# A change to a kernel

A Trainium2 kernel in Tile for eight cores. Each change is traced through the code before it is run; then its result is given, and at the end why.

## The inputs

From the reference program:

~~~python
D_MODEL = 1024
BATCH = 1
SEQ = 2048
DEPTH = 1
GRID_W = 64
CTX_LEN = 256
N_MIXERS = 2
N_A_LAYERS = (DEPTH + N_MIXERS - 1) // N_MIXERS
N_B_LAYERS = DEPTH // N_MIXERS
EPS = 1e-6
HG_EXPAND = 128
HG_HEADS = D_MODEL // HG_EXPAND
HG_DK = HG_EXPAND
HG_DV = D_MODEL // HG_HEADS
HG_F = HG_HEADS * HG_DK
CHUNK = 64
D_RNN = D_MODEL
LRU_BLOCKS = 4
LRU_BW = D_RNN // LRU_BLOCKS
LRU_CONV_W = 4
LRU_C = 8.0
D_FF = 2816
FFN_CONV_W = 3
kernel_name = "hybrid_hgrn2_rglru_convffn_prefix_dit"
_drawn_inputs = setup_float32
def setup_float32(seed: int = 0) -> dict:
    key = jax.random.key(0)
    ks = iter(jax.random.split(key, 32))
    nrm = lambda shape, s: jax.random.normal(next(ks), shape, jnp.float32) * s
    D = D_MODEL
    a0 = jax.random.uniform(next(ks), (N_B_LAYERS, 2, D_RNN), jnp.float32, 0.9, 0.999)
    sig = a0 ** (1.0 / LRU_C)
    lam = jnp.log(sig) - jnp.log1p(-sig)
    return {
        "x": nrm((BATCH, SEQ, D), 1.0),
        "c": nrm((BATCH, D), 1.0),
        "ctx": nrm((BATCH, CTX_LEN, D), 1.0),
        "c_ctx": nrm((D,), 1.0),
        "w_ada": nrm((DEPTH, D, 6 * D), D ** -0.5),
        "b_ada": nrm((DEPTH, 6 * D), 0.02),
        "norm_g": 1.0 + nrm((DEPTH, 2, D), 0.02),
        "hg_w_in": nrm((N_A_LAYERS, D, 5 * D), D ** -0.5),
        "hg_lb_logits": nrm((N_A_LAYERS + 1, 2, HG_F), 0.1),
        "hg_gnorm": 1.0 + nrm((N_A_LAYERS, HG_DV), 0.02),
        "hg_w_out": nrm((N_A_LAYERS, D, D), D ** -0.5),
        "lru_w_in": nrm((N_B_LAYERS, D, 2 * D_RNN), D ** -0.5),
        "lru_conv_w": nrm((N_B_LAYERS, LRU_CONV_W, D_RNN), LRU_CONV_W ** -0.5),
        "lru_conv_b": nrm((N_B_LAYERS, D_RNN), 0.02),
        "lru_wa": nrm((N_B_LAYERS, 2, LRU_BLOCKS, LRU_BW, LRU_BW), LRU_BW ** -0.5),
        "lru_ba": nrm((N_B_LAYERS, 2, D_RNN), 0.02),
        "lru_wx": nrm((N_B_LAYERS, 2, LRU_BLOCKS, LRU_BW, LRU_BW), LRU_BW ** -0.5),
        "lru_bx": nrm((N_B_LAYERS, 2, D_RNN), 0.02),
        "lru_lambda": lam,
        "lru_w_out": nrm((N_B_LAYERS, D_RNN, D), D_RNN ** -0.5),
        "ffn_w_up": nrm((DEPTH, D, 2 * D_FF), D ** -0.5),
        "ffn_conv_w": nrm((DEPTH, FFN_CONV_W, 2 * D_FF), FFN_CONV_W ** -0.5),
        "ffn_conv_b": nrm((DEPTH, 2 * D_FF), 0.02),
        "ffn_w_down": nrm((DEPTH, D_FF, D), D_FF ** -0.5),
        "final_g": 1.0 + nrm((D,), 0.02),
    }
def setup_float32(seed=0):
    import zlib
    import numpy as np
    out = dict(_drawn_inputs(seed))
    spreads = {}
    factors = {'ctx': 8.0,
     'c_ctx': 6.804,
     'norm_g': 3.368,
     'hg_lb_logits': 8.0,
     'hg_gnorm': 4.748,
     'ffn_conv_b': 5.261,
     'final_g': 2.82}
    for name, (base, spread) in spreads.items():
        noise = np.random.default_rng([zlib.crc32(name.encode()), seed]).standard_normal(out[name].shape)
        drawn = base * np.exp(spread * noise) if base else spread * noise
        out[name] = __import__('jax').numpy.asarray(drawn.astype(out[name].dtype))
    for name, factor in factors.items():
        out[name] = (out[name] * factor).astype(out[name].dtype)
    return out
def setup_inputs():
    return {k: jnp.asarray(v).astype(jnp.bfloat16) for k, v in setup_float32(0).items()}
~~~

## The kernel

This version passes the check below. Parts that the changes do not touch are left out, as marked.

~~~python
import numpy as np
from contextlib import ExitStack
from concourse import mybir
import concourse.bass as bass
from concourse.libnrt import PhysicalAddress, get_dma_mask_from_physical
from concourse.replica_groups import logical_to_physical_core_id
from concourse.masks import make_identity
AF = mybir.ActivationFunctionType
ALU = mybir.AluOpType
F32 = mybir.dt.float32
BF = mybir.dt.bfloat16
U16 = mybir.dt.uint16
D = 1024
KT = 8
NB = 4
C = 64
FF = 2816
NF = 22
EPS = 1e-6
GROUPS = [list(range(8))]
O_WOUT = 0
O_Q0 = 16384
O_OSRC = 40960
O_XT = 49280
O_HB = 53440
O_HC = 78016
O_WIN = 90304
O_Q1 = 53440
O_Q2 = 78016
O_ST = 100544
O_Q3 = 100544
O_WDN = 121024
O_TMP = 159424
O_WADA = 188448
O_H2 = 166080
O_AV = 170240
O_LAT = 181504
O_CT = 189696
FG = [(0, 6), (6, 6), (12, 5), (17, 5)]
BO = (0, -1, 1, 2, 3)
LNEXP = "natural_log_exp_and_others"
def input_shard_spec():
    return {}
def kernel(tc, ins, outs):
    nc = tc.nc
    pe, act, dve, pool, sp = nc.tensor, nc.scalar, nc.vector, nc.gpsimd, nc.sync
    out = outs[0]
    es = ExitStack()
    with es:
        def spool(name, bufs=1, **kw):
            return es.enter_context(tc.sbuf_pool(name=name, bufs=bufs, **kw))
        pid = sp.partition_id()
        cst = spool("cst")
        mp = spool("main")
        class Reg:
            def __init__(self, base):
                self.o = base
            def tile(self, shape, dt, name):
                n = 1
                for q in shape[1:]:
                    n *= q
                n *= 2 if dt in (BF, U16) else 4
                n = (n + 31) // 32 * 32
                t = mp.tile(shape, dt, name=name, offset=self.o, bufs=1, tag=name)
                self.o += n
                return t
        class Rot:
            def __init__(self, base, specs, bufs=2):
                self.m, self.nb = {}, {}
                for nm, nb, *bf in specs:
                    self.m[nm] = (base, nb)
                    self.nb[nm] = bf[0] if bf else bufs
                    base += nb * self.nb[nm]
                self.end = base
            def tile(self, shape, dt, name, tag=None):
                o, nb = self.m[tag or name]
                return mp.tile(shape, dt, name=name, offset=o, bufs=self.nb[tag or name],
                               tag="rot_" + (tag or name))
        ident = cst.tile([128, 128], BF, name="ident")
        make_identity(nc, ident[:])
        ones = cst.tile([128, 128], BF, name="ones")
        pool.memset(ones[:], 1.0)
        epst = cst.tile([128, 1], F32, name="epst")
        pool.memset(epst[:], EPS)
        half = cst.tile([128, 1], F32, name="half")
        pool.memset(half[:], -0.5)
        DDPOOL = True
        apid = act.partition_id()
        ep = Reg(O_TMP)
        epw = Reg(O_WADA)
        eq = Reg(O_Q0)
        wr = Reg(O_WIN)
        xt = ep.tile([128, 2, D], BF, name="xt")
        xv = ins["x"][0].rearrange("(j r t) d -> j r t d", j=NB, r=8)
        for j in range(NB):
            sp.dma_start(out=xt[(j % 2) * 64:(j % 2) * 64 + 64, j // 2, :],
                         in_=xv[j, bass.ds(pid, 1), :, :].rearrange("o t d -> (o t) d"))
        vc = cst.tile([16, 128], BF, name="vc")
        act.dma_start(out=vc[0:8, :], in_=ins["c"].rearrange("o (k p) -> (o k) p", p=128))
        act.dma_start(out=vc[8:16, :], in_=ins["c_ctx"].rearrange("(k p) -> k p", p=128))
        wada = epw.tile([128, KT, 256], BF, name="wada")
        wadb = epw.tile([128, KT, 512], BF, name="wadb")
        wada_v = ins["w_ada"][0].rearrange("(k p) n -> p k n", p=128)
        act.dma_start(out=wada[:], in_=wada_v[:, :, bass.ds(apid * 256, 256)])
        ct = ep.tile([32, D], BF, name="ct")
        sp.dma_start(out=ct[:], in_=ins["ctx"][0].rearrange("(r t) d -> r t d", r=8)[bass.ds(pid, 1), :, :]
                     .rearrange("o t d -> (o t) d"))
        win = wr.tile([128, KT, 5, 128], BF, name="win")
        win_v = ins["hg_w_in"][0].rearrange("(k p) (s h n) -> s p k h n", p=128, s=5, h=8)
        def load_win(s):
            return sp.dma_start(out=win[:, :, s, :],
                                in_=win_v[s][:, :, bass.ds(pid, 1), :].rearrange("p k o n -> p k (o n)"))
        load_win(1)
        load_win(2)
        v1 = cst.tile([80, 128], BF, name="v1")
# ... lines 116 to 120 left out
        sp.dma_start(out=v1[64:68, :], in_=lbv[bass.ds(pid, 1), :, :].rearrange("o a p -> (o a) p"))
        ps_es = ExitStack()
        pp = ps_es.enter_context(tc.psum_pool(name="pp", bufs=1))
        def after(dmas, inst):
            for d_ in dmas:
                tc.add_manual_dep(d_.ins, inst.ins.name,
                                  mybir.DependencyInfo(mybir.DependencyClass.Sync, mybir.DependencyReason.DATA),
                                  reason="order of the loads")
        act.preload_act_table_set(LNEXP)
        cps = pp.tile([128, 16], BF, name="cps", tag="tp", bufs=1)
        pe.transpose(cps[:], vc[:], ident[0:16, 0:16])
        cf = cst.tile([128, 16], F32, name="cf")
        dve.tensor_copy(out=cf[:], in_=cps[:])
        ce = cst.tile([128, 16], F32, name="ce")
# ... lines 135 to 137 left out
        csil = cst.tile([128, 16], BF, name="csil")
        dve.tensor_tensor(out=csil[:], in0=cf[:], in1=ce[:], op=ALU.mult)
        cs_v = csil[:].rearrange("p (s k) -> p k s", s=2)
        sq = ep.tile([128, D], BF, name="sq")
        sq2 = ep.tile([128, D], BF, name="sq2")
        ss = cst.tile([128, 3], F32, name="ss")
        rs = cst.tile([128, 3], F32, name="rs")
        xs = ep.tile([128, 2, D], BF, name="xs")
        cs = ep.tile([32, D], BF, name="cs")
        hs = ep.tile([128, NB, KT, C], BF, name="hs")
        hcs = ep.tile([128, KT, 32], BF, name="hcs")
        def norm_col(i, n):
            act.activation(out=rs[0:n, i:i + 1], in_=ss[0:n, i:i + 1], func=AF.Ln, scale=1.0 / D, bias=epst[0:n, :])
            act.activation(out=rs[0:n, i:i + 1], in_=rs[0:n, i:i + 1], func=AF.Exp, scale=-0.5)
        for i in range(2):
# ... lines 153 to 159 left out
            t = pp.tile([128, KT, 128], BF, name=f"xps{i}", tag="xp", bufs=1)
# ... lines 161 to 168 left out
        cxps = pp.tile([128, KT, 32], BF, name="cxps", tag="xp", bufs=1)
# ... lines 170 to 172 left out
        vps = pp.tile([128, 80], BF, name="vps", tag="tp", bufs=1)
        pe.transpose(vps[:, 0:69], v1[0:69, :], ident[0:69, 0:69])
        vec = cst.tile([128, 80], F32, name="vec")
        dve.tensor_copy(out=vec[:, 0:69], in_=vps[:, 0:69])
        gainv = vec[:, 68:69]
        msend = cst.tile([128, 6, 2], F32, name="msend")
        mrec1 = cst.tile([128, 8, 2, 2], F32, name="mrec1")
        mrec2 = cst.tile([128, 8, 4, 2], F32, name="mrec2")
        mps = pp.tile([128, 6, 2], F32, name="mps", tag="pj", bufs=4)
# ... lines 182 to 191 left out
        hb = [hp.tile([128, KT, 8, C], BF, name=f"hb{j}") for j in range(3)]
        hc = hp.tile([128, KT, 8, 32], BF, name="hc")
        hb.append(hp.tile([128, KT, 8, C], BF, name="hb3"))
# ... lines 195 to 202 left out
        shb = cst.tile([128, 2, KT], BF, name="shb")
        a1 = cst.tile([128, 2, KT], F32, name="a1")
# ... lines 205 to 209 left out
        after([load_win(s) for s in (0, 4)], a1i)
        after([sp.dma_start(out=wadb[:], in_=wada_v[:, :, bass.ds(pid * 512 + 2048, 512)])], a1i)
        xl = eq.tile([128, 2, D], BF, name="xl")
        sp.dma_start(out=xl[:], in_=ins["x"][0].rearrange("(r i p) d -> r p i d", r=8, p=128)[bass.ds(pid, 1)]
                     .rearrange("o p i d -> p (o i) d"))
        xh = eq.tile([2, D], BF, name="xh")
        sp.dma_start(out=xh[0:1, :], in_=ins["x"][0][bass.ds((pid * 256 + 2047) % 2048, 1), :])
        sp.dma_start(out=xh[1:2, :], in_=ins["x"][0][bass.ds((pid * 256 + 256) % 2048, 1), :])
        hmt = np.ones((8, 128, 2), np.float32)
        hmt[0, :, 0] = 0.0
        hmt[7, :, 1] = 0.0
        hmd = nc.inline_tensor(hmt, name="halo_mask")
        hm = cst.tile([128, 2], F32, name="hm")
        after([sp.dma_start(out=hm[:], in_=hmd[bass.ds(pid, 1), :, :].rearrange("o p t -> p (o t)"))], a1i)
        cw = cst.tile([88, 2, 128], BF, name="cw")
        cwv = ins["ffn_conv_w"][0].rearrange("t (m p) -> t m p", p=128)
        after([sp.dma_start(out=cw[0:44, 0, :], in_=cwv[0])], a1i)
        after([sp.dma_start(out=cw[44:88, 0, :], in_=cwv[1])], a1i)
        after([sp.dma_start(out=cw[0:44, 1, :], in_=cwv[2])], a1i)
        after([sp.dma_start(out=cw[44:88, 1, :], in_=ins["ffn_conv_b"][0].rearrange("(m p) -> m p", p=128))], a1i)
        fgb = cst.tile([128, D], BF, name="fgb")
        after([sp.dma_start(out=fgb[:], in_=ins["final_g"][:].partition_broadcast(128))], a1i)
        wout = Reg(O_WOUT).tile([128, KT, D], BF, name="wout")
        wout_v = ins["hg_w_out"][0].rearrange("(k p) n -> p k n", p=128)
        wup_v = ins["ffn_w_up"][0].rearrange("(k p) (s n) -> p s k n", p=128, s=2)
        wupq = [Reg(o).tile([128, 2, KT, n * 128], BF, name=f"wup{i}") for i, (o, (f0, n)) in
                enumerate(zip((O_Q0, O_Q1, O_Q2, O_Q3), FG))]
        wdn = Reg(O_WDN).tile([128, NF, D], BF, name="wdn")
        wdn_v = ins["ffn_w_down"][0].rearrange("(k p) n -> p k n", p=128)
        def load_up(i):
            f0, n = FG[i]
            r = []
            for s_ in range(2):
                for k in range(0, KT, 4):
                    r.append(sp.dma_start(out=wupq[i][:, s_, k:k + 4, :], in_=wup_v[:, s_, k:k + 4, f0 * 128:(f0 + n) * 128]))
            return r
        lm = cst.tile([128, 8], F32, name="lm")
# ... lines 247 to 251 left out
        lb = cst.tile([128, 2], F32, name="lb")
        omlb = cst.tile([128, 2], F32, name="omlb")
        nomlb = cst.tile([128, 2], F32, name="nomlb")
# ... lines 255 to 259 left out
        scm = Reg(O_OSRC + 6144).tile([128, 512], BF, name="scm")
        pool.memset(scm[:], 1.0)
        pool.memset(scm[:].rearrange("p (c t) -> p c t", t=C)[:, :, 0:1], 0.0)
        msk = []
        for d in range(2):
            mt = cst.tile([128, 4, 128], BF, name=f"msk{d}")
            pool.memset(mt[:], 1.0)
            for hf in range(2):
                blk = mt[hf * 64:hf * 64 + 64, :, :]
                own = blk[:, :, hf * 64:hf * 64 + 64]
                oth = blk[:, :, (1 - hf) * 64:(1 - hf) * 64 + 64]
                pool.memset(oth, 0.0)
                if d == 0:
                    pool.affine_select(out=own, in_=own, pattern=[[0, 4], [1, 64]], compare_op=ALU.is_ge,
                                       fill=0.0, base=0, channel_multiplier=-1)
                else:
                    pool.affine_select(out=own, in_=own, pattern=[[0, 4], [-1, 64]], compare_op=ALU.is_ge,
                                       fill=0.0, base=0, channel_multiplier=1)
            msk.append(mt)
# ... lines 279 to 284 left out
        E0 = cst.tile([128, 2, 36], F32, name="E0")
        E1T = cst.tile([128, 2, 36], F32, name="E1T")
        GAM = cst.tile([128, 2, 36], F32, name="GAM")
        vt = [st.tile([128, 2, 128], BF, name="vc_t")] + [st.tile([128, 4, 128], BF, name=f"vt{j}") for j in range(NB)]
        E1 = [[None] * NB for _ in range(2)]
        sbf = st.tile([128, 2, 32, 128], BF, name="sbf")
        sT = [[st.tile([128, 4, 128], BF, name=f"sT{d}{i}") for i in range(2)] for d in range(2)]
        kel = [kelr.tile([128, 512], BF, name=f"kel{d}") for d in range(2)]
        for d in range(2):
            pool.memset(kel[d][:], 0.0)
            for i in range(2):
                pool.memset(sT[d][i][:], 0.0)
        osr = Reg(O_OSRC)
        g1 = cst.tile([128, KT], F32, name="g1")
        sh2 = cst.tile([128, KT], F32, name="sh2")
        a2 = cst.tile([128, KT], F32, name="a2")
        g2 = cst.tile([128, KT], F32, name="g2")
        cwt = cst.tile([128, 4, 44], F32, name="cwt")
        xT = Reg(O_XT).tile([128, KT, 258], BF, name="xT")
        g2d = Reg(O_WADA + 4096).tile([128, KT, 128], BF, name="g2d")
        g2b = cst.tile([128, D], BF, name="g2b")
        LT = {}
        def qg_mm():
            bps2 = LT["b"] = pp.tile([128, 8], F32, name="bps2", tag="xp", bufs=1)
            for s, col in ((0, 0), (4, 4)):
                for k in range(KT):
                    pe.matmul(bps2[:, col:col + 1], lhsT=win[:, k, s, :], rhs=shb[:, 0, k:k + 1],
                              start=(k == 0), stop=(k == KT - 1))
        def qg_scale():
            for s, col in ((0, 0), (4, 4)):
                dve.tensor_copy(out=biv[:, col:col + 1], in_=LT["b"][:, col:col + 1])
                for k in range(KT):
                    dve.tensor_scalar(out=win[:, k, s, :], in0=win[:, k, s, :], scalar1=a1[:, 0, k:k + 1], scalar2=None,
                                      op0=ALU.mult)
        def mods_late():
            mps2 = LT["m"] = pp.tile([128, 6, 2], F32, name="mps2", tag="xp", bufs=1)
            for m in range(2, 6):
                for k in range(KT):
                    pe.matmul(mps2[:, m, :], lhsT=wadb[:, k, (m - 2) * 128:(m - 1) * 128], rhs=cs_v[:, k, :],
                              start=(k == 0), stop=(k == KT - 1))
        def mods_send():
            dve.tensor_copy(out=msend[:, 2:6, :], in_=LT["m"][:, 2:6, :])
            with tc.collective(replica_groups=GROUPS, shared_outs=[mrec2[:]], sems=1, stream="m") as cc:
                inc = cc.remote_dma_broadcast_einops(mrec2[:], msend[:, 2:6, :], remote_sem=cc.sems[0],
                                                     repeat="R P M F -> S P R M F")
                cc.wait_inc(cc.sems[0], inc, acquire=[mrec2[:]])
        def g2_vec():
            m2 = mrec2[:].rearrange("p r m s -> p (r m) s")
            dve.tensor_tensor(out=g1[:], in0=m2[:, 0:8, 0], in1=vec[:, 32:40], op=ALU.add)
            dve.tensor_tensor(out=sh2[:], in0=m2[:, 8:16, 0], in1=vec[:, 40:48], op=ALU.add)
            dve.tensor_tensor(out=a2[:], in0=m2[:, 16:24, 0], in1=vec[:, 48:56], op=ALU.add)
            dve.scalar_tensor_tensor(out=a2[:], in0=a2[:], scalar=1.0, in1=vec[:, 8:16], op0=ALU.add, op1=ALU.mult)
            dve.tensor_tensor(out=g2[:], in0=m2[:, 24:32, 0], in1=vec[:, 56:64], op=ALU.add)
            for k in range(KT):
                dve.tensor_scalar(out=g2d[:, k, :], in0=ident[:], scalar1=g2[:, k:k + 1], scalar2=None, op0=ALU.mult)
        def g2_mm(hh):
            t = LT["g", hh] = pp.tile([128, 512], F32, name="g2p", tag="xp", bufs=1)
            pe.matmul(t[:], lhsT=ones[:], rhs=g2d[:, 4 * hh:4 * hh + 4, :], start=True, stop=True)
        def g2_cp(hh):
            dve.tensor_copy(out=g2b[:, hh * 512:hh * 512 + 512], in_=LT["g", hh][:])
        def x_t(i):
            t = LT["x", i] = pp.tile([128, KT, 128], BF, name="xtp", tag="xp", bufs=1)
            for k in range(KT):
                pe.transpose(t[:, k, :], xl[:, i, k * 128:(k + 1) * 128], ident[:])
        def x_tc(i):
            dve.tensor_copy(out=xT[:, :, 1 + 128 * i:129 + 128 * i], in_=LT["x", i][:])
        def x_halo():
            t = LT["h"] = pp.tile([128, KT, 2], BF, name="xtp2", tag="tp", bufs=1)
            for k in range(KT):
                pe.transpose(t[:, k, :], xh[:, k * 128:(k + 1) * 128], ident[0:2, 0:2])
        def x_halo_c():
            dve.tensor_copy(out=xT[:, :, 0:258:257], in_=LT["h"][:])
        def conv_vec(i):
            t = LT["c", i] = pp.tile([128, 88], BF, name="cwp", tag="tp", bufs=1)
            pe.transpose(t[:], cw[:, i, :], ident[0:88, 0:88])
        def conv_vec_c(i):
            dve.tensor_copy(out=cwt[:, 2 * i:2 * i + 2, :].rearrange("p a m -> p (a m)"), in_=LT["c", i][:])
        ms = es.enter_context(ExitStack())
        ms.enter_context(tc.manual_schedule(engines={mybir.EngineType.Activation, mybir.EngineType.PE,
                                                     mybir.EngineType.DVE, mybir.EngineType.Pool}))
        bps = pp.tile([128, 8], F32, name="bps", tag="pj", bufs=4)
        biv = cst.tile([128, 8], F32, name="biv")
        def bias_col(s, which, col):
            for k in range(KT):
                pe.matmul(bps[:, col:col + 1], lhsT=win[:, k, s, :], rhs=shb[:, which, k:k + 1],
                          start=(k == 0), stop=(k == KT - 1))
        wc = Reg(O_OSRC).tile([128, KT, 3, 128], BF, name="wc")
# ... lines 372 to 380 left out
        vbp = pp.tile([1, 2, 128], F32, name="vbp", tag="tp", bufs=1)
        vbr = cst.tile([1, 2, 128], BF, name="vbr")
# ... lines 383 to 386 left out
        for k in range(KT):
            pool.tensor_scalar(out=wc[:, k, 2, :], in0=win[:, k, 3, :], scalar1=a1[:, 1, k:k + 1], scalar2=0.0,
                               op0=ALU.mult, op1=ALU.add)
            dve.tensor_scalar(out=win[:, k, 3, :], in0=win[:, k, 3, :], scalar1=a1[:, 0, k:k + 1], scalar2=None,
                              op0=ALU.mult)
        after([sp.dma_start(out=wout[:, k:k + 4, :], in_=wout_v[:, k:k + 4, :]) for k in (0, 4)], a1i)
# ... lines 393 to 395 left out
        GRP = ((0, -1), (1, 2), (3,))
        NPH = 2 * len(GRP) + 2
        grp_of = {b: i for i, g_ in enumerate(GRP) for b in g_}
        res = {"pj": 4, "tp": 1, "u": 1, "xp": 1, "sg": 6, "kk": 4, "bb": 3, "e2": 2, "kec": 2, "q_": 2, "S0": 5, "S1": 5,
               "ktf": 3}
        class Op:
            def __init__(self, eng, cost, fn, deps=(), acq=None, rel=(), ph=None, ready=0.0, bias=0.0):
                self.eng, self.cost, self.fn, self.deps = eng, cost, fn, [d_ for d_ in deps if d_ is not None]
                self.acq, self.rel, self.ph, self.ready, self.bias = acq, list(rel), ph, ready, bias
                self.readers = 0
                for o in self.rel:
                    o.readers += 1
                self.end = None
                ops.append(self)
        BOL = [(b, d) for b in BO for d in range(2)]
        ARR = {0: 26.0, -1: 27.6, 1: 30.6, 2: 33.6, 3: 36.5}
        T = {}
        M, SGO, KKO, LNO, SCO, DDO, E0O, E2O, EEO, KEO, TPO, KTO = ({} for _ in range(12))
        VO, VCO, UO, GMO = {}, {}, {}, {}
        SB_O = {}
        def w_of(b, d):
            return (lambda k: wc[:, k, d, :]) if b < 0 else (lambda k: win[:, k, 1 + d, :])
        def dims(b):
            n = 256 if b < 0 else 512
            return n, n // C
        def mm512(key, name, w, h, n=512):
            ps = pp.tile([128, 512], F32, name=name, tag="pj", bufs=4)
            for k in range(KT):
                pe.matmul(ps[:, 0:n], lhsT=w(k), rhs=h[:, k, :, :], start=(k == 0), stop=(k == KT - 1))
            T[key] = ps
        def f_m(b, d):
            mm512(("z", b, d), "zps", w_of(b, d), hc if b < 0 else hb[b], dims(b)[0])
        def f_s(b, d):
            n = dims(b)[0]
            sg = T["sg", b, d] = tmp.tile([128, 512], F32, name="sg")
            bc = (5 if b < 0 else 1) + d
            act.activation(out=sg[:, 0:n], in_=T["z", b, d][:, 0:n], func=AF.Sigmoid, bias=biv[:, bc:bc + 1])
        def f_kk(b, d):
            n = dims(b)[0]
            kk = T["kk", b, d] = kkr.tile([128, 512], BF, name="kk")
            pool.tensor_scalar(out=kk[:, 0:n], in0=T["sg", b, d][:, 0:n], scalar1=nomlb[:, d:d + 1],
                               scalar2=omlb[:, d:d + 1], op0=ALU.mult, op1=ALU.add)
        def f_ln(b, d):
            n = dims(b)[0]
            sg = T["sg", b, d]
            act.activation(out=sg[:, 0:n], in_=sg[:, 0:n], func=AF.Ln, scale=omlb[:, d:d + 1], bias=lb[:, d:d + 1])
        def f_scan(b, d):
            n = dims(b)[0]
            lf = T["sg", b, d]
            bb = T["bb", b, d] = tmp.tile([128, 512], F32, name="bb")
            r = slice(None, None, 1 if d == 0 else -1)
            dve.tensor_tensor_scan(out=bb[:, 0:n][:, r], data0=scm[:, 0:n], data1=lf[:, 0:n][:, r], initial=0.0,
                                   op0=ALU.mult, op1=ALU.add)
        def views(b, d):
            n, nch = dims(b)
            ref, last = (C // 2, C - 1) if d == 0 else (C - 1 - C // 2, 0)
            return (T["bb", b, d][:, 0:n].rearrange("p (c t) -> p c t", t=C),
                    T["sg", b, d][:, 0:n].rearrange("p (c t) -> p c t", t=C), ref, last, nch)
        def f_dd(b, d):
            b3, d3, ref, last, nch = views(b, d)
            pool.tensor_tensor(out=d3, in0=b3, in1=b3[:, :, ref:ref + 1].to_broadcast([128, nch, C]), op=ALU.subtract)
        def f_e0(b, d):
            b3, d3, ref, last, nch = views(b, d)
            act.activation(out=E0[:, d, pos(b, d):pos(b, d) + nch], in_=b3[:, :, ref], func=AF.Exp)
        def f_e2(b, d):
            b3, d3, ref, last, nch = views(b, d)
            n = dims(b)[0]
            e2 = T["e2", b, d] = tmp.tile([128, 512], BF, name="e2")
            act.activation(out=e2[:, 0:n], in_=T["sg", b, d][:, 0:n], func=AF.Exp, scale=-1.0)
            act.activation(out=E1T[:, d, pos(b, d):pos(b, d) + nch], in_=d3[:, :, last], func=AF.Exp)
        def f_ee(b, d):
            ee = E1[d][b] = st.tile([128, 512], BF, name=f"qe_{d}_{b}")
            act.activation(out=ee[:], in_=T["sg", b, d][:], func=AF.Exp)
        def f_ke(b, d):
            n = dims(b)[0]
            ke = st.tile([128, 512], BF, name=f"ke_{d}_{b}") if b >= 0 else tmp.tile([128, 256], BF, name="kec")
            dve.tensor_tensor(out=ke[:, 0:n], in0=T["kk", b, d][:, 0:n], in1=T["e2", b, d][:, 0:n], op=ALU.mult)
            T["ke", b, d] = ke
        def f_tp(b, d):
            tp = T["tp", b, d] = pp.tile([128, 4, 128], BF, name="tp", tag="tp", bufs=1)
            for i in range(dims(b)[0] // 128):
                pe.transpose(tp[:, i, :], T["ke", b, d][:, i * 128:(i + 1) * 128], ident[:])
        def f_kt(b, d, eng):
            n4 = dims(b)[0] // 128
            if d == 0:
                kt = mp.tile([128, 4, 128], BF, name=f"kt_{d}_{b}", tag="ktf", bufs=3, offset=ktf)
            else:
                kt = st.tile([128, n4, 128], BF, name=f"kt_{d}_{b}")
            (dve.tensor_copy if eng == "DVE" else act.copy)(out=kt[:, 0:n4, :], in_=T["tp", b, d][:, 0:n4, :])
            T["kt", b, d] = kt
        def f_v(b):
            h = hc if b < 0 else hb[b]
            ps = pp.tile([128, 4, 128], F32, name="vps2", tag="pj", bufs=4)
            g = 4 if b < 0 else 2
            for i in range(dims(b)[0] // 128):
                pe.matmul(ps[:, i, :], lhsT=ones[0:1, :], rhs=vbr[0:1, 1 if b < 0 else 0, :], start=True, stop=False)
                for k in range(KT):
                    w = wc[:, k, 2, :] if b < 0 else win[:, k, 3, :]
                    pe.matmul(ps[:, i, :], lhsT=h[:, k, i * g:(i + 1) * g, :].rearrange("p r t -> p (r t)"), rhs=w,
                              start=False, stop=(k == KT - 1))
            T["v", b] = ps
        def f_vc(b):
            n4 = dims(b)[0] // 128
            act.copy(out=vt[b + 1][:, 0:n4, :], in_=T["v", b][:, 0:n4, :])
        def f_u(b, d):
            ue = pp.tile([128, 4, 128], F32, name="ue", tag="ue")
            uo = pp.tile([128, 4, 128], F32, name="uo", tag="uo")
            kt, v_ = T["kt", b, d], vt[b + 1]
            for i in range(dims(b)[1] // 2):
                pe.matmul(ue[:, i, :], lhsT=kt[0:64, i, :], rhs=v_[0:64, i, :], start=True, stop=True)
                pe.matmul(uo[:, i, :], lhsT=kt[64:128, i, :], rhs=v_[64:128, i, :], start=True, stop=True)
            T["u", b, d] = (ue, uo)
        def f_gam(b, d):
            lo, hi = pos(b, d), pos(b, d) + dims(b)[1]
            step = -1 if d == 0 else 1
            if b < 0:
                lo, hi = (lo + 1, hi) if d == 0 else (lo, hi - 1)
            dve.tensor_tensor(out=GAM[:, d, lo:hi], in0=E0[:, d, lo:hi], in1=E1T[:, d, lo + step:hi + step], op=ALU.mult)
        def f_sbf(b, d, c, eng, prev):
            p = pos(b, d) + c
            step = -1 if d == 0 else 1
            o, i = sbf[:, d, b * 8 + c, :], T["S", prev][:]
            if eng == "Pool":
                pool.tensor_scalar(out=o, in0=i, scalar1=E1T[:, d, p + step:p + step + 1], scalar2=E0[:, d, p:p + 1],
                                   op0=ALU.mult, op1=ALU.mult)
            elif eng == "ACT":
                act.mul(out=o, in_=i, mul=GAM[:, d, p:p + 1])
            else:
                dve.tensor_scalar(out=o, in0=i, scalar1=GAM[:, d, p:p + 1], scalar2=None, op0=ALU.mult)
        def f_st(b, d, c, prev, key):
            u = T["u", b, d][c % 2][:, c // 2, :]
            s2 = T["S", key] = mp.tile([128, 128], F32, name="S", tag=f"S{d}", bufs=5, offset=O_ST + 2560 * d)
            if prev is None:
                dve.tensor_copy(out=s2[:], in_=u)
            else:
                p = pos(b, d) + c
                dve.scalar_tensor_tensor(out=s2[:], in0=T["S", prev][:], scalar=GAM[:, d, p:p + 1], in1=u,
                                         op0=ALU.mult, op1=ALU.add)
        def f_q(b):
            mm512(("q", b), "qps", lambda k: win[:, k, 0, :], hb[b])
        def f_qs(b):
            sg = T["qs", b] = tmp.tile([128, 512], BF, name="sgq", tag="sg")
            act.activation(out=sg[:], in_=T["q", b][:], func=AF.Sigmoid, bias=biv[:, 0:1])
        def f_qq(b):
            q_ = T["q_", b] = tmp.tile([128, 512], BF, name="q_")
            dve.scalar_tensor_tensor(out=q_[:], in0=T["q", b][:], scalar=biv[:, 0:1], in1=T["qs", b][:], op0=ALU.add,
                                     op1=ALU.mult)
        def f_qe(b, d):
            dve.tensor_tensor(out=E1[d][b][:], in0=E1[d][b][:], in1=T["q_", b][:], op=ALU.mult)
        def f_g(b):
            mm512(("g", b), "gps", lambda k: win[:, k, 4, :], hb[b])
        def f_gs(b):
            sg = T["gs", b] = tmp.tile([128, 512], BF, name="sgg", tag="sg")
            act.activation(out=sg[:], in_=T["g", b][:], func=AF.Sigmoid, bias=biv[:, 4:5])
        def f_gg(b):
            g_ = T["gg", b] = st.tile([128, 512], BF, name=f"g_{b}")
            dve.scalar_tensor_tensor(out=g_[:], in0=T["g", b][:], scalar=biv[:, 4:5], in1=T["gs", b][:], op0=ALU.add,
                                     op1=ALU.mult)
        c3 = lambda t_: t_[:].rearrange("p (c t) -> p c t", t=C)
        def f_kel(b, d):
            ea = 0 if d == 0 else 32
            pool.tensor_copy(out=c3(kel[d])[:, :, ea:ea + 32], in_=c3(T["ke", b, d])[:, :, ea:ea + 32])
        def f_sc(b, d):
            sc = T["sc", b, d] = pp.tile([128, 4, 128], F32, name="sc", tag="pj", bufs=4)
            ea, la = (0, 32) if d == 0 else (32, 0)
            ke = T["ke", b, d]
            for i in range(4):
                o3 = sc[:, i, :].rearrange("p (c t) -> p c t", t=C)
                q3 = c3(E1[d][b])[:, 2 * i:2 * i + 2, :]
                pe.matmul(o3[:, :, ea:ea + 32], lhsT=kel[d][:, i * 128:(i + 1) * 128], rhs=q3[:, :, ea:ea + 32],
                          start=True, stop=True)
                pe.matmul(o3[:, :, la:la + 32], lhsT=ke[:, i * 128:(i + 1) * 128], rhs=q3[:, :, la:la + 32],
                          start=True, stop=True)
        def f_mk(b, d, it):
            dve.copy_predicated(out=sT[d][it % 2][:], mask=msk[d][:].bitcast(U16), data=T["sc", b, d][:])
        def f_o(b, it):
            op = T["o", b] = pp.tile([128, 512], F32, name="op", tag="pj", bufs=4)
            for i in range(4):
                sl = op[:, i * 128:(i + 1) * 128]
                pe.matmul(sl, lhsT=vt[b + 1][:, i, :], rhs=sT[0][it % 2][:, i, :], start=True, stop=False)
                pe.matmul(sl, lhsT=vt[b + 1][:, i, :], rhs=sT[1][it % 2][:, i, :], start=False, stop=False)
                for c in (2 * i, 2 * i + 1):
                    for d in range(2):
                        pe.matmul(op[:, c * C:(c + 1) * C], lhsT=sbf[:, d, b * 8 + c, :],
                                  rhs=E1[d][b][:, c * C:(c + 1) * C], start=False, stop=(c % 2 == 1 and d == 1))
        def f_sq(b):
            sq_ = T["osq", b] = tmp.tile([128, 512], BF, name="osq", tag="q_")
            act.activation(out=sq_[:], in_=T["o", b][:], func=AF.Square)
        def f_ms(b):
            m_ = T["ms", b] = pp.tile([128, 512], F32, name="ms", tag="xp", bufs=1)
            pe.matmul(m_[:], lhsT=ones[:], rhs=T["osq", b][:], start=True, stop=True)
        def f_rl(b):
            rr = T["rr", b] = tmp.tile([128, 512], F32, name="orr", tag="bb")
            act.activation(out=rr[:], in_=T["ms", b][:], func=AF.Ln, scale=1.0 / 128, bias=epst[:])
        def f_re(b):
            rb = T["rb", b] = tmp.tile([128, 512], BF, name="orb", tag="e2")
            act.activation(out=rb[:], in_=T["rr", b][:], func=AF.Exp, scale=-0.5)
        def f_gr(b):
            gr = T["gr", b] = kkr.tile([128, 512], BF, name="ogr", tag="kk")
            dve.tensor_tensor(out=gr[:], in0=T["gg", b][:], in1=T["rb", b][:], op=ALU.mult)
        def f_os(b):
            if "osrc" not in T:
                osrc = T["osrc"] = osr.tile([128, 8, 258], BF, name="osrc")
                pool.memset(osrc[:, 0, 0:1], 0.0)
                pool.memset(osrc[:, 7, 257:258], 0.0)
            osrc = T["osrc"]
            dve.scalar_tensor_tensor(out=osrc[:, 2 * b:2 * b + 2, 1:257], in0=T["o", b][:].rearrange("p (s t) -> p s t", s=2),
                                     scalar=gainv, in1=T["gr", b][:].rearrange("p (s t) -> p s t", s=2), op0=ALU.mult,
                                     op1=ALU.mult)
        from functools import partial as P_
        for b, d in BOL:
            hf = 0.5 if b < 0 else 1.0
            gi_ = grp_of[b]
            i = (b, d)
            m = M[i] = Op("PE", 2.0 * hf, P_(f_m, b, d), [M[b_, d_] for b_, d_ in BOL if grp_of[b_] < gi_], acq="pj",
                          ready=ARR[b])
            s = SGO[i] = Op("ACT", .1 + .47 * hf, P_(f_s, b, d), [m], acq="sg", rel=[m], ph=2 * gi_)
# ... lines 613 to 622 left out
            ke = KEO[i] = Op("DVE", .08 + .26 * hf, P_(f_ke, b, d), [e2, kk], rel=[kk, e2], acq="kec" if b < 0 else None)
            tp_ = TPO[i] = Op("PE", .27 * hf, P_(f_tp, b, d), [ke], acq="tp", rel=[ke] if b < 0 else [])
            KTO[i] = Op(("ACT", "DVE"), (.5 * hf, .05 + .28 * hf), P_(f_kt, b, d), [tp_], rel=[tp_], acq="ktf" if d == 0 else None)
            if d == 1:
                v = VO[b] = Op("PE", 3.3 * hf, P_(f_v, b), acq="pj", ready=ARR[b])
                VCO[b] = Op("ACT", .48 * hf, P_(f_vc, b), [v], rel=[v])
        qw = Op("PE", .5, qg_mm, [VO[1]], acq="xp")
        qws = [Op("DVE", 2.6, qg_scale, [qw], rel=[qw])]
        def chain(b, d, prev, slot):
            i = (b, d)
            u = UO[i] = Op("PE", .4 if b >= 0 else .2, P_(f_u, b, d), [KTO[i], VCO[b], slot], acq="u",
                           rel=[KTO[i]] if d == 0 else [])
            pb = None if b < 0 else ((b - 1 if b > 0 else -1) if d == 0 else (b + 1 if b < 3 else -1))
# ... lines 636 to 648 left out
        SBF_O = {(b, d): [] for b in range(NB) for d in range(2)}
# ... lines 650 to 654 left out
        QO, QE, GO, GG = {}, {}, {}, {}
        allm = list(M.values())
        for b in (3, 2, 1, 0):
            q = QO[b] = Op("PE", 2.0, P_(f_q, b), allm + qws + list(VCO.values()), acq="pj")
            qs = Op("ACT", .57, P_(f_qs, b), [q], acq="sg", ph=NPH - 2)
            qq = Op("DVE", .66, P_(f_qq, b), [qs], acq="q_", rel=[q, qs])
            for d in range(2):
                QE[b, d] = Op("DVE", .34, P_(f_qe, b, d), [qq, EEO[b, d]], rel=[qq])
        for b in (3, 2, 1, 0):
            g = GO[b] = Op("PE", 2.0, P_(f_g, b), allm + qws + list(VCO.values()), acq="pj")
            gs = Op("ACT", .57, P_(f_gs, b), [g], acq="sg", ph=NPH - 2)
            GG[b] = Op("DVE", .66, P_(f_gg, b), [gs], rel=[g, gs])
        SCR, MK, OO, FIN = {}, {}, {}, {}
        allg = list(GO.values()) + list(QO.values())
        for it, b in enumerate((3, 2, 1, 0)):
            for d in range(2):
                kl = Op("Pool", .34, P_(f_kel, b, d), [KEO[b, d], SCR.get((b + 1, d))])
                sc = SCR[b, d] = Op("PE", .5, P_(f_sc, b, d), [kl, QE[b, d], OO.get(b + 2)], acq="pj")
                MK[b, d] = Op("DVE", .6, P_(f_mk, b, d, it), [sc, OO.get(b + 2)], rel=[sc])
            o = OO[b] = Op("PE", 1.7, P_(f_o, b, it), [MK[b, 0], MK[b, 1], VCO[b]] + SBF_O[b, 0] + SBF_O[b, 1] + allg
                           + list(QE.values()), acq="pj")
            sq_ = Op("ACT", .48, P_(f_sq, b), [o], acq="q_", ph=NPH - 1)
            ms_ = Op("PE", .27, P_(f_ms, b), [sq_], acq="xp", rel=[sq_])
            rl = Op("ACT", .57, P_(f_rl, b), [ms_], acq="bb", rel=[ms_], ph=NPH - 1)
            re = Op("ACT", .52, P_(f_re, b), [rl], acq="e2", rel=[rl], ph=NPH - 1)
            gr = Op("DVE", .34, P_(f_gr, b), [re, GG[b]], acq="kk", rel=[re])
            FIN[b] = Op("DVE", .66, P_(f_os, b), [gr], rel=[gr, o])
        mo = Op("PE", .8, mods_late, acq="xp", bias=100, ready=48.0)
        mod = Op("DVE", .1, mods_send, [mo], rel=[mo], bias=100)
        mod = Op("CC", 7.0, lambda: None, [mod])
        xo = None
        for i in range(2):
            xo = Op("PE", .9, P_(x_t, i), [mo, xo], acq="xp", ready=47.0, bias=-200)
            xo = Op("DVE", .6, P_(x_tc, i), [xo], rel=[xo], bias=-200)
        xo = Op("PE", .3, x_halo, [mo, xo], acq="tp", ready=47.0, bias=-200)
        xo = Op("DVE", .1, x_halo_c, [xo], rel=[xo], bias=-200)
        for i in range(2):
            xo = Op("PE", .1, P_(conv_vec, i), [mo, xo], acq="tp", ready=47.0, bias=-200)
            xo = Op("DVE", .2, P_(conv_vec_c, i), [xo], rel=[xo], bias=-200)
        go = Op("DVE", 1.7, g2_vec, [mod], bias=-300)
        for i in range(2):
            gp = Op("PE", .25, P_(g2_mm, i), [go], acq="xp", bias=-300)
            go = Op("DVE", .6, P_(g2_cp, i), [gp], rel=[gp], bias=-300)
        succ = {o: [] for o in ops}
        for o in ops:
            o.deps = list(dict.fromkeys(o.deps))
            for d_ in o.deps:
                succ[d_].append(o)
        cmin = lambda o: min(o.cost) if isinstance(o.cost, tuple) else o.cost
        for o in reversed(ops):
            o.pri = 0.0
        def rank(o, memo={}):
            if id(o) not in memo:
                memo[id(o)] = cmin(o) + .12 + max([rank(x) for x in succ[o]], default=0.0)
            return memo[id(o)]
        for o in ops:
            o.pri = rank(o) + o.bias
        now, phase = 25.0, 0
        free = {"PE": 25.0, "ACT": 25.0, "DVE": 25.0, "Pool": 25.0, "CC": 0.0}
        todo = list(ops)
        releases = []
        nph = [sum(1 for o in ops if o.ph == i) for i in range(NPH)]
        LAT = .12
        while todo:
            for r in [r for r in releases if r[0] <= now + 1e-9]:
                res[r[1]] += 1
                releases.remove(r)
            did = False
            cand = [o for o in todo if o.ready <= now + 1e-9 and all(d_.end is not None and d_.end + LAT <= now + 1e-9
                                                                     for d_ in o.deps)]
            cand.sort(key=lambda o: -o.pri)
            for o in cand:
                engs = o.eng if isinstance(o.eng, tuple) else (o.eng,)
                costs = o.cost if isinstance(o.cost, tuple) else (o.cost,)
                for e_, c_ in zip(engs, costs):
                    if free[e_] > now + 1e-9 or (o.acq and res[o.acq] == 0):
                        continue
                    if o.ph is not None and o.ph != phase:
                        continue
                    if len(engs) > 1:
                        o.fn(eng=e_)
                    else:
                        o.fn()
                    if o.acq:
                        res[o.acq] -= 1
                    o.end = free[e_] = now + c_
                    for r in o.rel:
                        r.readers -= 1
                        r.lastend = max(getattr(r, "lastend", 0.0), o.end)
                        if r.readers == 0 and r.acq:
                            releases.append((r.lastend + LAT, r.acq))
                    todo.remove(o)
                    did = True
                    if o.ph is not None:
                        nph[o.ph] -= 1
                        if nph[o.ph] == 0 and phase < NPH - 1:
                            phase += 1
                            if phase % 2 == 1:
                                act.preload_act_table_set(LNEXP)
                            free["ACT"] += 1.3
                    break
            if not did:
                nxt = [f for f in free.values() if f > now + 1e-9] + [r[0] for r in releases if r[0] > now + 1e-9]
                nxt += [o.ready for o in todo if o.ready > now + 1e-9]
                nxt += [o.end + LAT for o in ops if o.end is not None and o.end + LAT > now + 1e-9]
                assert nxt, (res, phase, [(o.eng, o.fn.func.__name__, o.fn.args) for o in todo[:30] if hasattr(o.fn, 'func')])
                now = min(nxt)
        ms.close()
        osrc = T["osrc"]
        dve.tensor_copy(out=osrc[:, 0:7, 257], in_=osrc[:, 1:8, 1])
        dve.tensor_copy(out=osrc[:, 1:8, 0], in_=osrc[:, 0:7, 256])
        oT = osr.tile([128, 8, 258], BF, name="oT")
        with tc.collective(replica_groups=GROUPS, shared_outs=[oT[:]], sems=1) as cc:
            inc = cc.remote_dma_broadcast_einops(oT[:], osrc[:], remote_sem=cc.sems[0], rearrange="R P S F -> S P R F")
            a2a = cc.last_trigger
            cc.wait_inc(cc.sems[0], inc, acquire=[oT[:]])
        load_up(1)
        for i in (2, 3):
            after(load_up(i), a2a)
        wdl = []
        for k in range(0, NF, 4):
            n_ = min(4, NF - k)
            wdl.append(sp.dma_start(out=wdn[:, k:k + n_, :], in_=wdn_v[:, k:k + n_, :]))
        after(wdl, a2a)
        ps_es.close()
        ps_es2 = ExitStack()
        pq = ps_es2.enter_context(tc.psum_pool(name="pq", bufs=1))
        avr = Reg(O_AV)
        ctr = Reg(O_CT)
        latT = avr.tile([128, KT, 258], F32, name="latT")
        sqt = ctr.tile([128, KT, 258], BF, name="sqt")
        r2 = ctr.tile([128, 258], F32, name="r2")
        h2 = Reg(O_H2).tile([128, KT, 258], BF, name="h2")
        identf = cst.tile([128, 128], F32, name="identf")
        dve.tensor_copy(out=identf[:], in_=ident[:])
        lat = Reg(O_LAT).tile([128, 2, D], F32, name="lat")
        av = Reg(O_AV + 8256).tile([128, NF, 256], BF, name="av")
        ft = Rot(O_CT, [("t10", 1024), ("t11", 1024), ("t20", 1024), ("t21", 1024), ("t30", 512), ("t31", 512), ("sl", 512)])
        allr = Reg(O_Q0).tile([128, 2, 2, 8, 512], BF, name="allr")
        UP = {}
        def warm(n_):
            t = pq.tile([128, 512], F32, name="warm", tag="mi")
            for _ in range(n_):
                pe.matmul(t[:], lhsT=ones[:], rhs=wout[:, 0, 0:512], start=True, stop=True)
        def up_new(f, s):
            UP[f, s] = pq.tile([128, 258], F32, name="up", tag="up", bufs=5)
        def up_mm(f, s, k):
            gi = max(i for i in range(4) if FG[i][0] <= f)
            fl = f - FG[gi][0]
            pe.matmul(UP[f, s][:], lhsT=wupq[gi][:, s, k, fl * 128:(fl + 1) * 128], rhs=h2[:, k, :],
                      start=(k == 0), stop=(k == KT - 1))
        def conv(f):
            uu = []
            for s in range(2):
                m = s * NF + f
                up = UP[f, s]
                t1 = ft.tile([128, 256], F32, name="t1", tag=f"t1{s}")
                act.activation(out=t1[:], in_=up[:, 1:257], func=AF.Identity, scale=cwt[:, 1, m:m + 1], bias=cwt[:, 3, m:m + 1])
                t2 = ft.tile([128, 256], F32, name="t2", tag=f"t2{s}")
                dve.scalar_tensor_tensor(out=t2[:], in0=up[:, 0:256], scalar=cwt[:, 0, m:m + 1], in1=t1[:], op0=ALU.mult, op1=ALU.add)
                t3 = ft.tile([128, 256], BF, name="t3", tag=f"t3{s}")
                dve.scalar_tensor_tensor(out=t3[:], in0=up[:, 2:258], scalar=cwt[:, 2, m:m + 1], in1=t2[:], op0=ALU.mult, op1=ALU.add)
                uu.append(t3)
            sl = ft.tile([128, 256], BF, name="sl")
            act.activation(out=sl[:], in_=uu[0][:], func=AF.Silu)
            pool.tensor_tensor(out=av[:, f, :], in0=sl[:], in1=uu[1][:], op=ALU.mult)
        with tc.manual_schedule(engines={mybir.EngineType.PE, mybir.EngineType.Activation, mybir.EngineType.DVE}):
            warm(12)
            msp = pq.tile([128, 258], F32, name="msp", tag="mi")
            def ms_mm(m):
                pe.matmul(msp[:], lhsT=ones[:], rhs=sqt[:, m, :], start=(m == 0), stop=(m == KT - 1))
            for m in range(KT):
                yp = pq.tile([128, 258], F32, name="yp", tag="up", bufs=5)
                for k in range(8):
                    pe.matmul(yp[:], lhsT=wout[:, k, m * 128:(m + 1) * 128], rhs=oT[:, k, :], start=(k == 0), stop=(k == 7))
                dve.scalar_tensor_tensor(out=latT[:, m, :], in0=yp[:], scalar=g1[:, m:m + 1], in1=xT[:, m, :],
                                         op0=ALU.mult, op1=ALU.add)
                act.activation(out=sqt[:, m, :], in_=latT[:, m, :], func=AF.Square)
                if m >= 2:
                    ms_mm(m - 2)
            ms_mm(KT - 2)
            ms_mm(KT - 1)
            act.activation(out=r2[:], in_=msp[:], func=AF.Ln, scale=1.0 / D, bias=epst[:])
            act.activation(out=r2[:], in_=r2[:], func=AF.Exp, scale=-0.5)
            warm(8)
            for f in range(2):
                for s in range(2):
                    up_new(f, s)
            for m in range(KT):
                hx = mp.tile([128, 258], F32, name="hx", offset=O_CT + 6144, bufs=2)
                dve.scalar_tensor_tensor(out=hx[:], in0=latT[:, m, :], scalar=a2[:, m:m + 1], in1=r2[:],
                                         op0=ALU.mult, op1=ALU.mult)
                act.activation(out=h2[:, m, :], in_=hx[:], func=AF.Identity, bias=sh2[:, m:m + 1])
                dve.tensor_tensor(out=h2[:, m, 0:258:257], in0=h2[:, m, 0:258:257], in1=hm[:], op=ALU.mult)
                for f in range(2):
                    for s in range(2):
                        up_mm(f, s, m)
            conv(0)
            conv(1)
        def lat_tr(i, hh):
            t = pq.tile([128, 4, 128], F32, name="ltp", tag="mi")
            for k in range(4):
                pe.transpose(t[:, k, :], latT[:, hh * 4 + k, 1 + i * 128:129 + i * 128], identf[:])
            act.activation(out=lat[:, i, hh * 512:hh * 512 + 512], in_=t[:].rearrange("p k n -> p (k n)"), func=AF.Copy)
        for f in range(2, NF):
            for s in range(2):
                up_new(f, s)
                for k in range(KT):
                    up_mm(f, s, k)
            conv(f)
            if 7 <= f < 15:
                for i in range(2):
                    pool.memset(allr[:, i, (f - 7) // 4, (f - 7) % 4 * 2:(f - 7) % 4 * 2 + 2, :].bitcast(F32), 0.0)
            if 16 <= f < 20:
                lat_tr((f - 16) // 2, f % 2)
        l2r = Reg(O_WOUT)
        def to_rank0(i, hh, res):
            dst = allr[:, i, :, :] if hh is None else allr[:, i, hh, :, :]
            with tc.collective(replica_groups=GROUPS, shared_outs=[dst], sems=1, stream=f"o{i}{hh}") as cc:
                for arm in tc.SwitchCoreId([mybir.EngineType.Pool]):
                    r = arm.logical % 8
                    phys = [logical_to_physical_core_id(arm.logical - r + x, arm.node_id_4) for x in range(8)]
                    masks = [get_dma_mask_from_physical(p_, phys[0]) for p_ in phys]
                    home = PhysicalAddress.from_phys(phys[0])
                    cc.remote_dma(dst[:, r, :], res, remote_sem=cc.sems[0], pid=home.pnc, routing_id=home.rid,
                                  dma_engine_mask=masks[r])
                    if r == 0:
                        cc.wait_inc(cc.sems[0], sum(bin(m_).count("1") for m_ in masks), acquire=[dst])
        for i in range(2):
            l2 = l2r.tile([128, D], F32, name=f"l2_{i}")
            junk = l2r.tile([128, D], BF, name=f"junk{i}")
            fs = cst.tile([128, 4], F32, name=f"fs{i}")
            cols = ((0, 512), (512, 1024)) if i == 0 else ((0, 512), (512, 768), (768, 1024))
            for n_, (c0, c1) in enumerate(cols):
                dp = pq.tile([128, 512], F32, name="dp", tag="dp", bufs=2)
                for f in range(NF):
                    pe.matmul(dp[:, 0:c1 - c0], lhsT=av[:, f, i * 128:(i + 1) * 128], rhs=wdn[:, f, c0:c1],
                              start=(f == 0), stop=(f == NF - 1))
                dve.tensor_tensor(out=l2[:, c0:c1], in0=dp[:, 0:c1 - c0], in1=g2b[:, c0:c1], op=ALU.mult)
                dve.tensor_tensor(out=l2[:, c0:c1], in0=l2[:, c0:c1], in1=lat[:, i, c0:c1], op=ALU.add)
                act.activation(out=junk[:, c0:c1], in_=l2[:, c0:c1], func=AF.Square, accum_out=fs[:, n_:n_ + 1])
            for n_ in range(1, len(cols)):
                pool.tensor_tensor(out=fs[:, 0:1], in0=fs[:, 0:1], in1=fs[:, n_:n_ + 1], op=ALU.add)
            pool.tensor_scalar(out=fs[:, 0:1], in0=fs[:, 0:1], scalar1=1.0 / D, scalar2=EPS, op0=ALU.mult, op1=ALU.add)
            pool.tensor_tensor(out=fs[:, 0:1], in0=fs[:, 0:1], in1=half[:], op=ALU.pow)
            for hh in range(2):
                res = l2r.tile([128, 512], BF, name=f"res{i}{hh}")
                hs_ = slice(hh * 512, hh * 512 + 512)
                dve.scalar_tensor_tensor(out=res[:], in0=l2[:, hs_], scalar=fs[:, 0:1], in1=fgb[:, hs_], op0=ALU.mult, op1=ALU.mult)
                to_rank0(i, hh, res[:])
                sp.dma_start(out=out[0].rearrange("(r i p) d -> i p r d", r=8, p=128)[i][:, :, hs_], in_=allr[:, i, hh])
        ps_es2.close()
~~~

## The check

Each version is built for the chip and then run in the instruction-level simulator with its race detector on. The run must end, and the outputs must be finite and agree with the reference within bounds. A version can fail by a data race, a semaphore race, a deadlock, NaN or inf, wrong values, a read of memory that it has not written, or a refusal by the build. The simulator fills memory that was never written with NaN and refuses most reads of bytes that still belong to an earlier tile. Tile gives a tile its slot at its first write; tiles of one tag take their slots in the order in which the code first writes them, while other ready work may be reordered; a deadlock over slots is found when the kernel is built.

## Change 1, to the kernel above

~~~diff
--- before.py
+++ after.py
@@ -759,6 +759,9 @@
                 nxt += [o.end + LAT for o in ops if o.end is not None and o.end + LAT > now + 1e-9]
                 assert nxt, (res, phase, [(o.eng, o.fn.func.__name__, o.fn.args) for o in todo[:30] if hasattr(o.fn, 'func')])
                 now = min(nxt)
+        wt = pp.tile([128, 512], F32, name="warm0", tag="xp", bufs=1)
+        for _ in range(12):
+            pe.matmul(wt[:], lhsT=ones[:], rhs=sbf[:, 0, 0:4, :], start=True, stop=True)
         ms.close()
         osrc = T["osrc"]
         dve.tensor_copy(out=osrc[:, 0:7, 257], in_=osrc[:, 1:8, 1])
@@ -793,7 +796,7 @@
         allr = Reg(O_Q0).tile([128, 2, 2, 8, 512], BF, name="allr")
         UP = {}
         def warm(n_):
-            t = pq.tile([128, 512], F32, name="warm", tag="mi")
+            t = pq.tile([128, 512], F32, name="warm", tag="dp", bufs=2)
             for _ in range(n_):
                 pe.matmul(t[:], lhsT=ones[:], rhs=wout[:, 0, 0:512], start=True, stop=True)
         def up_new(f, s):
@@ -819,7 +822,6 @@
             act.activation(out=sl[:], in_=uu[0][:], func=AF.Silu)
             pool.tensor_tensor(out=av[:, f, :], in0=sl[:], in1=uu[1][:], op=ALU.mult)
         with tc.manual_schedule(engines={mybir.EngineType.PE, mybir.EngineType.Activation, mybir.EngineType.DVE}):
-            warm(12)
             msp = pq.tile([128, 258], F32, name="msp", tag="mi")
             def ms_mm(m):
                 pe.matmul(msp[:], lhsT=ones[:], rhs=sqt[:, m, :], start=(m == 0), stop=(m == KT - 1))
@@ -845,7 +847,7 @@
                 dve.scalar_tensor_tensor(out=hx[:], in0=latT[:, m, :], scalar=a2[:, m:m + 1], in1=r2[:],
                                          op0=ALU.mult, op1=ALU.mult)
                 act.activation(out=h2[:, m, :], in_=hx[:], func=AF.Identity, bias=sh2[:, m:m + 1])
-                dve.tensor_tensor(out=h2[:, m, 0:258:257], in0=h2[:, m, 0:258:257], in1=hm[:], op=ALU.mult)
+                pool.tensor_tensor(out=h2[:, m, 0:258:257], in0=h2[:, m, 0:258:257], in1=hm[:], op=ALU.mult)
                 for f in range(2):
                     for s in range(2):
                         up_mm(f, s, m)
@@ -856,6 +858,8 @@
             for k in range(4):
                 pe.transpose(t[:, k, :], latT[:, hh * 4 + k, 1 + i * 128:129 + i * 128], identf[:])
             act.activation(out=lat[:, i, hh * 512:hh * 512 + 512], in_=t[:].rearrange("p k n -> p (k n)"), func=AF.Copy)
+        ms2 = es.enter_context(ExitStack())
+        ms2.enter_context(tc.manual_schedule(engines={mybir.EngineType.PE}))
         for f in range(2, NF):
             for s in range(2):
                 up_new(f, s)
@@ -865,8 +869,9 @@
             if 7 <= f < 15:
                 for i in range(2):
                     pool.memset(allr[:, i, (f - 7) // 4, (f - 7) % 4 * 2:(f - 7) % 4 * 2 + 2, :].bitcast(F32), 0.0)
-            if 16 <= f < 20:
-                lat_tr((f - 16) // 2, f % 2)
+            if 5 <= f < 9:
+                lat_tr((f - 5) // 2, (f - 5) % 2)
+        ms2.close()
         l2r = Reg(O_WOUT)
         def to_rank0(i, hh, res):
             dst = allr[:, i, :, :] if hh is None else allr[:, i, hh, :, :]
~~~

### Trace

1. The diff in order.
 - Before `ms.close()`: new tile `wt` [128,512] F32 in `pp`, tag "xp", bufs=1, with 12 matmuls from `ones` and `sbf[:, 0, 0:4, :]`.
 - `warm`: tile moves from tag "mi" to tag "dp", bufs=2, in `pq`.
 - `warm(12)` is removed.
 - The halo multiply on `h2[:, m, 0:258:257]` moves from `dve` to `pool`.
 - A manual schedule of PE alone, `ms2`, wraps the loop `for f in range(2, NF)`.
 - `lat_tr` moves from f = 16..19 to f = 5..8, with indices (0,0),(0,1),(1,0),(1,1) as before.
 - `ms2.close()` follows the loop.

2. `wt`: who writes its operands first? `ones` comes from `pool.memset`. `sbf[:, 0, 0:4, :]` is written by `f_sbf(0, 0, c, ...)` for c = 0..3, since `o` is `sbf[:, d, b * 8 + c, :]`. `f_o(0, it)` already reads those same columns in `rhs`/`lhsT` order, and the `while todo` loop has emitted every op before the new lines. The moving operand is 4*128 = 512 columns, so one bank. Both operands are bf16. This closes on `lhsT=sbf[:, d, b * 8 + c, :]` in `f_o`.

3. Can `wt` wait for ever on the one "xp" slot? Earlier holders are `bps2`, `mps2`, `xtp`, `g2p`, `ms`. Their readers are `qg_scale`, `mods_send`, `x_tc`, `g2_cp`, `f_rl`, all emitted before `wt` on DVE or ACT. Nothing after `wt` is needed for those releases. `wt` has no reader, and its last accessor is its twelfth matmul. Then `ps_es.close()` hands the banks on. All 12 matmuls use start=True, so each overwrites; the Trainium skill's PSUM page says MATMULs complete in program order. No fault.

4. `warm` in "dp". Banks of `pq`: "up" 5, "mi" 1, "dp" 2, in total 8, as before. `warm(8)` makes one "dp" tile; the later `dp` tiles also name bufs=2, so the tag is consistent. `warm(8)` reads `wout`, which the `yp` matmuls have already read. The removed `warm(12)` produced nothing that is read, so no wait is lost with it; `msp` becomes the first "mi" tile and is read by the Ln activation into `r2`.

5. Halo multiply on Pool. `h2` and `hm` are SBUF tiles, so the rule that GpSimd cannot touch PSUM is not involved. Output bf16, inputs bf16 and F32 with [128,2] shapes; `f_sbf` already has Pool convert F32 to bf16, although through `tensor_scalar`. Mixed inputs to `tensor_tensor` are plausible, but no printed line shows such a pair on Pool. Ordering is by tile accesses: ACT writes `h2[:, m, :]`, Pool rewrites columns 0 and 257, PE reads in `up_mm(f, s, m)`. ACT to Pool to PE goes one way, and Pool is outside that manual schedule, as `conv`'s Pool multiply already was. In place on the same element, same partitions. No cycle here.

6. PE manual order over f. Trip f = 2: two "up" tiles, 16 matmuls. By then f = 0, 1 hold four of five "up" slots, released by `conv(0)` and `conv(1)` on ACT and DVE, which depend only on earlier PE work. So the "up" tag alone does not stall. The `allr` memset from f = 7 covers 16384..49152, over `wup0` (16384..40960), `osrc` and `oT`; `wup0` serves f = 0..5, already passed on PE. That closes too.

7. `lat_tr` early: where does `lat` lie, and who owns those bytes at f = 5? `lat` starts at O_LAT = 181504 and takes 2*1024*4 = 8192 bytes, to 189696. `latT` starts at O_AV = 170240 and takes 8*258*4 = 8256, to 178496. `av` starts at O_AV + 8256 = 178496 and takes 22*256*2 = 11264, to 189760. So `av` covers all of `lat`.

8. How can the passing version live with that? A tile gets its place at its first write. `av` is first written in `conv(0)`, so the ACT copy into `lat` must wait until `av` is released, after its last reader, the `dp` matmuls. Before the change, PE was not manually ordered after `conv(1)`, so transposes blocked on "mi" could be left behind. The `dp` matmuls need `av`, `wdn` and two "dp" banks, which are freed by `dve.tensor_tensor(out=l2[:, c0:c1], in0=dp..., in1=g2b...)`; that line does not read `lat`. All `av` readers can finish, then `lat` is written and the adds run. The overlap was survivable because PE work could be reordered.

9. Does that escape survive? In `ms2` PE follows code order.
 - f = 5: up matmuls, then `lat_tr(0, 0)` writes the first `ltp` in the single "mi" slot (`msp` released). Its ACT copy to `lat[:, 0, 0:512]` needs `lat`'s bytes, and waits for `av`'s release.
 - f = 6: 16 up matmuls, `conv(6)`, then `lat_tr(0, 1)` needs "mi" again. The first `ltp` is freed only after that ACT copy. PE's next instruction cannot be placed.
 - f = 7 and on: `up_mm(7, ...)` stands behind the f = 6 transposes on PE. So `av[:, 7..21, :]` is never written, and the `dp` matmuls, which read every f of `av`, never run.
 - `av`'s release waits on those matmuls. Cycle: the ACT copy waits for `av`'s release, that release for the `dp` matmuls, those for up f = 7..21, those for the f = 6 transposes, those for "mi", and "mi" for the ACT copy.

10. Could `lat` take its bytes before `av`? The Pool multiply of `conv(0)` needs only `up` of f = 0, available well before PE reaches f = 5. Even if it slipped behind, `lat` is read by `in1=lat[:, i, c0:c1]`, added after the `dp` product, which needs `av`; `av` would wait for `lat`'s release and the cycle would close the other way. Neither order gets out.

11. One more reach of the same overlap: `av` ends at 189760, 64 bytes into "t10" slot 0 (189696..190720). That was so before, and the second "t10" slot at 190720 remains usable, which adds nothing to the cycle.

12. Weighing. Operand legality on Pool is a small doubt; `wt` and `warm` close. The slot cycle among `lat`, `av` and the one "mi" bank follows from printed offsets and PE's fixed order, on every schedule, and slot deadlocks are found when the kernel is built. The forecast is a deadlock at the build.

Verdict before the run: it deadlocks (chance of passing: 7 in 100).

### Result

The version deadlocked.

~~~text
concourse.bass_interp.DeadlockException: Deadlock detected!
Tile dp_3896 (needed by I-3897, InstMatmult from kernel.py::896) is waiting for a slot of tag 'dp' (without tag= or offset=, a tile's tag is its name) of pool 'pq' (bufs=2); all of that tag's slots are held by dp_2672, dp_2698.
Tile lat_1754 (needed by I-2105, InstActivation from kernel.py::860) is waiting for a slot of tag 'lat' (without tag= or offset=, a tile's tag is its name) of pool 'main' (bufs=1); live tiles on the bytes of that tag's free slots: av_1755.
Tile ltp_2139 (needed by I-2140, InstMatmult from kernel.py::859) is waiting for a slot of tag 'mi' of pool 'pq' (bufs=1); all of that tag's slots are held by ltp_2100.
If the tiles on a line above must be live at the same time, raise bufs= for their tag or give some of them another tag.
If tiles on the same bytes must be live at the same time, give one of them other bytes, for example with offset= or a larger ring window.
Core 0, ins I-2141, InstMatmult from kernel.py::859 deadlocked waiting for instruction I-2140, InstMatmult from kernel.py::859 to start in instruction I-2141
Core 0, ins I-2142, InstMatmult from kernel.py::859 deadlocked waiting for instruction I-2140, InstMatmult from kernel.py::859 to start in instruction I-2142
Core 0, ins I-2144, InstActivation from kernel.py::860 deadlocked waiting for instruction I-2141, InstMatmult from kernel.py::859 to complete in instruction I-2144
Core 0, ins I-2144, InstActivation from kernel.py::860 deadlocked waiting for instruction I-2143, InstMatmult from kernel.py::859 to complete in instruction I-2144
Core 0, ins I-2144, InstActivation from kernel.py::860 deadlocked waiting for instruction I-2142, InstMatmult 
~~~

## Trying a fix

Step 9 found it: lat_1754 waits under live av_1755, so ltp_2100 keeps the "mi" slot that ltp_2139 needs. Giving lat the finished wout's bytes, and l2r the finished wup1's, keeps the early transposes and PE order; moving lat_tr later would undo them.

~~~diff
--- before.py
+++ after.py
@@ -791,5 +791,5 @@
         identf = cst.tile([128, 128], F32, name="identf")
         dve.tensor_copy(out=identf[:], in_=ident[:])
-        lat = Reg(O_LAT).tile([128, 2, D], F32, name="lat")
+        lat = Reg(O_WOUT).tile([128, 2, D], F32, name="lat")
         av = Reg(O_AV + 8256).tile([128, NF, 256], BF, name="av")
         ft = Rot(O_CT, [("t10", 1024), ("t11", 1024), ("t20", 1024), ("t21", 1024), ("t30", 512), ("t31", 512), ("sl", 512)])
@@ -873,5 +873,5 @@
                 lat_tr((f - 5) // 2, (f - 5) % 2)
         ms2.close()
-        l2r = Reg(O_WOUT)
+        l2r = Reg(O_Q1)
         def to_rank0(i, hh, res):
             dst = allr[:, i, :, :] if hh is None else allr[:, i, hh, :, :]
~~~

The tile lat takes 0..8192; wout's last readers, warm(8), precede f = 5 on PE. The l2r tiles total 16384 bytes, 53440..69824, inside wup1 (to 78016), last read at f = 11 and before any dp matmul. No wait returns to a blocked transpose. Remaining risks are the Pool multiply with mixed dtypes, not reached by a printed result, and a later fault that the deadlock hid; both look small. Chance of passing: 87 in 100.

The patched version passed the check.

The run confirms that the new bases for `lat` and `l2r` end the deadlock for the build and the simulator; the patched version was not run on a chip. It cures the fault and keeps the early transposes. Neither hunk ran alone. In the forecast, "before any dp matmul" is false: the held "dp" tiles show such matmuls placed before block 7. Completed `dp` sums follow f = 11. By size, the 20480 bytes of `wup2` at `O_Q2` would also hold the 16384 bytes of `l2r`; that base was not run.

## Why change 1 failed

The deciding rule is the checker's slot rule: a tile takes its bytes at its first write and waits while another live tile holds them. Tiles placed by offset that overlap keep their first writes in program order, and `conv(0)` stands before every `lat_tr`. Before the change, PE had no manual order after `conv(1)`, so later `up` and `dp` work could pass blocked transposes.

On a chip. The build stops while the instructions are being ordered, so no program exists and nothing reaches a chip.

The trace in hindsight. The cycle held, but one clause of step 9 is too wide: it says that the `dp` matmuls never run. The message's two held `dp` tiles follow from the same stall. A tile takes its slot at its first write, so at least their first matmuls had been placed; the ones that read `av[:, 7..21, :]` cannot run, and so neither tile is released. Steps 7 and 9 decided the case.

Step 3's list of earlier "xp" holders leaves out `xps0`, `xps1` and `cxps`, whose readers are left out.

Step 8's account of why the earlier order survived is an inference from the code, not run separately. The patched version, changed only in two base offsets, settles the doubts of steps 2 to 5 for the build and the simulator: `wt`, `warm` in "dp", and the mixed-dtype Pool multiply. Step 11's 64-byte overlap is still in that version, which passes with it.

To carry over. When a change fixes PE's order or moves transposes earlier, add up in bytes which live tile holds the destination of each PSUM copy, and check whether releasing it needs PE work now placed behind a tile that waits for the PSUM slot which that copy must free.
